# A change to a kernel

A Trainium2 kernel in raw Bass. Each change is traced through the code before it is run; then its result is given, and at the end why.

## The inputs

From the reference program:

~~~python
D_MODEL = 1024
BATCH = 1
SEQ = 1024
DEPTH = 2
CTX_LEN = 256
GRID_W = 64
N_MIXERS = 2
N_HEADS = 16
N_KV_HEADS = 4
HEAD_DIM = D_MODEL // N_HEADS
GROUP = N_HEADS // N_KV_HEADS
Q_WIDTH = N_HEADS * HEAD_DIM
KV_WIDTH = N_KV_HEADS * HEAD_DIM
WINDOW = 128
Q_BLOCK = 128
ROPE_BASE = 10000.0
AXIS_ROT = HEAD_DIM // 2
F_GROUPS = 4
N_EXPERTS = 64
TOP_K = 8
N_EXPERT_GROUPS = 8
TOPK_GROUPS = 4
EXPERT_FF = D_MODEL // 4
SHARED_FF = D_MODEL // 4
ROUTED_SCALE = 2.5
MOE_BLOCK = 128
N_ATTN_LAYERS = (DEPTH + N_MIXERS - 1) // N_MIXERS
N_FNET_LAYERS = DEPTH // N_MIXERS
DEEPNORM_ALPHA = (2.0 * DEPTH) ** 0.25
DEEPNORM_BETA = (8.0 * DEPTH) ** -0.25
LN_EPS = 1e-5
MOD_EPS = 1e-6
kernel_name = "hybrid_swa_fnet_moe_diffusion_trunk"
_drawn_inputs = setup_inputs
def setup_inputs(seed: int = 0) -> dict:
    key = jax.random.key(seed)
    ks = jax.random.split(key, 20)
    f32 = jnp.float32
    D = D_MODEL
    def nrm(k, shape, s):
        return jax.random.normal(k, shape, f32) * s
    qkv_col_scale = jnp.concatenate([jnp.ones((Q_WIDTH + KV_WIDTH,), f32),
                                     jnp.full((KV_WIDTH,), DEEPNORM_BETA, f32)])
    return {
        "x": nrm(ks[0], (BATCH, SEQ, D), 1.0),
        "c": nrm(ks[1], (BATCH, D), 1.0),
        "ctx": nrm(ks[2], (BATCH, CTX_LEN, D), 1.0),
        "c_ctx": nrm(ks[3], (D,), 1.0),
        "w_ada": nrm(ks[4], (DEPTH, D, 6 * D), D ** -0.5),
        "b_ada": nrm(ks[5], (DEPTH, 6 * D), 0.02),
        "ln_g": 1.0 + nrm(ks[6], (DEPTH, 2, D), 0.02),
        "ln_b": nrm(ks[7], (DEPTH, 2, D), 0.02),
        "attn_w_qkv": nrm(ks[8], (N_ATTN_LAYERS, D, Q_WIDTH + 2 * KV_WIDTH), D ** -0.5) * qkv_col_scale,
        "attn_w_o": nrm(ks[9], (N_ATTN_LAYERS, Q_WIDTH, D), Q_WIDTH ** -0.5 * DEEPNORM_BETA),
        "attn_sinks": nrm(ks[10], (N_ATTN_LAYERS, N_HEADS), 0.5),
        "fnet_w": nrm(ks[11], (N_FNET_LAYERS, D, D), D ** -0.5 * DEEPNORM_BETA),
        "router_w": nrm(ks[12], (DEPTH, D, N_EXPERTS), D ** -0.5),
        "router_bias": nrm(ks[13], (DEPTH, N_EXPERTS), 0.01),
        "exp_w_gate": nrm(ks[14], (DEPTH, N_EXPERTS, D, EXPERT_FF), D ** -0.5),
        "exp_w_up": nrm(ks[15], (DEPTH, N_EXPERTS, D, EXPERT_FF), D ** -0.5),
        "exp_w_down": nrm(ks[16], (DEPTH, N_EXPERTS, EXPERT_FF, D), EXPERT_FF ** -0.5 * DEEPNORM_BETA),
        "sh_w_gate": nrm(ks[17], (DEPTH, D, SHARED_FF), D ** -0.5),
        "sh_w_up": nrm(ks[18], (DEPTH, D, SHARED_FF), D ** -0.5),
        "sh_w_down": nrm(ks[19], (DEPTH, SHARED_FF, D), SHARED_FF ** -0.5 * DEEPNORM_BETA),
    }
def setup_inputs(seed=0):
    import zlib
    import numpy as np
    out = dict(_drawn_inputs(seed))
    spreads = {}
    factors = {'attn_sinks': 8.0}
    for name, (base, spread) in spreads.items():
        noise = np.random.default_rng([zlib.crc32(name.encode()), seed]).standard_normal(out[name].shape)
        drawn = base * np.exp(spread * noise) if base else spread * noise
        out[name] = __import__('jax').numpy.asarray(drawn.astype(out[name].dtype))
    for name, factor in factors.items():
        out[name] = (out[name] * factor).astype(out[name].dtype)
    return out
~~~

## The kernel

This version passes the check below. Parts that the changes do not touch are left out, as marked.

~~~python
from contextlib import ExitStack
import numpy as np
import concourse.bass as bass
from concourse import mybir
F32 = mybir.dt.float32
BF16 = mybir.dt.bfloat16
I32 = mybir.dt.int32
U32 = mybir.dt.uint32
ALU = mybir.AluOpType
ACT = mybir.ActivationFunctionType
AX = mybir.AxisListType.X
ds = bass.ds
P = 128
D = 1024
SEQ = 1024
CTX = 256
KT = D // P
NT = SEQ // P
CT = CTX // P
HEADS, KV_HEADS, HD = 16, 4, 64
# ... lines 21 to 27 left out
DEPTH = 2
ALPHA = (2.0 * DEPTH) ** 0.25
LN_EPS, MOD_EPS = 1e-5, 1e-6
FG = 4
FGW = D // FG
RING = 4
# ... lines 34 to 47 left out
YROWS = SEQ + P
DUMMY = SEQ
TABLE = 256
KSLOTS = NT + 2 + CT
CHUNK = 512
class Links:
    def __init__(self, eng, sem, base=0):
        self.eng, self.sem, self.base, self.n = eng, sem, base, 0
# ... lines 56 to 84 left out
    first, last = {}, {}
# ... lines 86 to 102 left out
def constants():
# ... lines 104 to 112 left out
    before = np.where(p[:, None] <= p[None, :], 0, gone)
    after = np.where(p[None, :] <= p[:, None], 0, gone)
    mask = np.stack([before, 0 * before, after], 1)
# ... lines 116 to 135 left out
        turns, _, last = schedule(l)
# ... lines 137 to 140 left out
    return {
# ... lines 142 to 152 left out
        "slots": np.tile((np.arange(9)[:, None] * P + p[None, :]).reshape(1, -1).astype(f), (P, 1)),
# ... lines 154 to 156 left out
def trunk(nc, A, out):
    dram = lambda name, shape, dt=F32: nc.dram_tensor(name, shape, dt).ap()
    q_dram = dram("qT_scratch", [NT, P, KT * P])
    u_dram = dram("u_scratch", [SEQ + P, D])
    y_dram = [dram(f"y_scratch{l}", [2 * YROWS, D]) for l in range(DEPTH)]
# ... lines 162 to 164 left out
    with ExitStack() as whole:
# ... lines 166 to 169 left out
            def sb(name, shape, dt=F32):
                return ctx.enter_context(nc.sbuf_tensor(name + tag, shape, dt))
            def ps(name, shape, dt=F32):
                return ctx.enter_context(nc.psum_tensor(name + tag, shape, dt))
            def sem(name):
                made.append(nc.alloc_semaphore(name + tag))
                return made[-1]
# ... lines 177 to 183 left out
        sb, _, sem = pools(whole)
# ... lines 185 to 190 left out
        shift1, scale1, gate1, shift2, scale2, gate2 = (mod[:, i * D:(i + 1) * D] for i in range(6))
# ... lines 192 to 197 stand in the diff
                sp.dma_start(mod[:, 0:2 * D], acc_dram[:, 0]).then_inc(early_sum_in, 16)
# ... lines 199 to 204 stand in the diff
                        rstd=sb("rstd", [P, 1]), asked=sem("var_ready"), ready=sem("root_ready"))
# ... lines 206 to 233 left out
        def project_qkv(kT, v, modc, mask, sink):
# ... lines 235 to 238 left out
            HALF = WIDE // 2
            LATER = len(ROUNDS) * KT * 2
            with ExitStack() as ctx:
# ... lines 242 to 245 left out
                uT = sb("uT", [P, KT, P])
# ... lines 247 to 252 left out
                spare = sb("ada_w", [P, 3, HALF])
# ... lines 254 to 262 left out
                stage = qk[:, 0:2 * CHUNK].rearrange("p (v c) -> p v c", v=2)
                psT = ps("psT", [P, KT, P])
# ... lines 265 to 279 left out
                own, mod_own, rope_own = sem("ada_own"), sem("mod_own"), sem("rope_own")
                u_done, uT_mm, uT_done = sem("u_done"), sem("uT_mm"), sem("uT_done")
# ... lines 282 to 298 left out
                with nc.Block(no_gpsimd_drain=True) as block:
# ... lines 300 to 362 left out
                    def _(dve):
# ... lines 364 to 392 left out
                        def rotate(s, t):
# ... lines 394 to 402 left out
                            src = qk[:].rearrange("p (h x b c) -> p h x b c", x=2, b=2, c=HD // 4)
# ... lines 404 to 434 left out
                        for s in range(N + 2):
# ... lines 436 to 445 left out
                            if 0 <= s - 2 < N:
                                dve.wait_ge(T_done, s - 1)
                                slot = s - 2 + NT + 2 if s - 2 < CT else s - 2 - CT + 1
# ... lines 449 to 460 left out
                    def _(act):
# ... lines 462 to 472 left out
                        for s in range(N + 2):
                            if 0 <= s - 1 < N:
                                is_ctx = s - 1 < CT
                                act.wait_ge(mm_done, s)
                                slot = s - 1 + NT + 2 if is_ctx else s - 1 - CT + 1
# ... lines 478 to 496 left out
                    def _(pe):
# ... lines 498 to 528 left out
                        for s in range(N + 2):
                            if 0 <= s - 1 < N:
# ... lines 531 to 539 left out
                                for c in (2,) if is_ctx else (2, 0, 1):
                                    if c == 0 and s - 1 > CT:
                                        pe.wait_ge(qk_done, s - 1 - CT)
                                    for k in range(KT):
                                        cols = w_kv[:, k] if c == 2 else w_q[:, k, c * 512:(c + 1) * 512]
# ... lines 545 to 568 left out
        def attend(kT, v, w_o, oT, first_q, mask, sink):
# ... lines 570 to 574 left out
            with ExitStack() as ctx:
# ... lines 576 to 588 left out
                set_up, own = sem("att_set_up"), sem("att_own")
                q_in = [sem(f"q_in{i}") for i in range(2)]
                w_in, zeroed, zero_out = sem("w_o_in"), sem("zero_rows_done"), sem("zero_rows_out")
# ... lines 592 to 605 left out
                def slot(t, j):
# ... lines 607 to 611 left out
                with nc.Block(no_gpsimd_drain=True) as block:
                    @block.sync
                    def _(sp):
                        def load(t):
                            sp.dma_start(qT[:, t % 2].rearrange("p k c -> p (k c)"), q_dram[t]).then_inc(q_in[t % 2], 16)
# ... lines 617 to 815 left out
        def mix(layer, src, w, logits, place, moving, ids, skey, slots, small,
                hot, pad, idx, xg, own_sems, first_mm, yo_out, load_in, load_down, expert):
            with ExitStack() as ctx:
                sb, ps, sem = pools(ctx)
                E, DEEP = EXPERTS, 4
# ... lines 821 to 823 left out
                lnp = sb("lnp1", [P, 2, D])
                u = sb("u2", [P, 2, D])
                uT = sb("u2T", [P, DEEP, KT, P])
# ... lines 827 to 847 left out
                yo = [mod[:, 0:D], old(D)]
# ... lines 849 to 861 left out
                psT = ps("mixT", [P, KT, P])
                psY = ps("mixY", [P, 2, 512])
                psG = ps("mixG", [P, 2, FF])
                psR = ps("mixR", [P, 512])
                psD = ps("mixD", [P, 2, 512])
# ... lines 867 to 869 left out
                own, hown, rown = sem("mix_own"), sem("sh_own"), sem("route_own")
                y_mm, u_done, wd_done = sem("y_mm"), sem("u2_done"), sem("sh_down_gated")
                uT_mm, uT_done, l_mm, l_done = (sem(n) for n in ("u2T_mm", "u2T_done", "l_mm", "l_done"))
                ut_done = sem("u2_blocks_done")
                g_mm, e_done, h_done = (sem(n) for n in ("g_mm", "sh_e_done", "sh_h_done"))
                hT_mm, hT_done, d_mm, yo_done = (sem(n) for n in ("hT_mm", "hT_done", "d_mm", "yo_done"))
# ... lines 876 to 881 left out
                with nc.Block(no_gpsimd_drain=True) as block:
# ... lines 883 to 1111 left out
                    def _(pe):
# ... lines 1113 to 1200 left out
                        for t in range(NT):
                            for _, rr, p, n in pieces(turns[0]):
                                last = pe.matmul(psG[p:p + n, 0, 0:3], hot[:, 0, t, p:p + n], moving[:, t, rr, 0:3],
                                                 start=t == 0, stop=t == NT - 1)
# ... lines 1205 to 1216 stand in the diff
                idx_all = sb("idx_all", [P, TABLE])
                w_all = sb("w_all", [P, TABLE])
# ... lines 1219 to 1233 left out
                psD = ps("exD", [P, 2, 512])
# ... lines 1235 to 1239 left out
                H_mm, hT_done, d_mm, y_done, out_idx = (sem(n) for n in ("H_mm", "ex_hT_done", "ex_d_mm", "ex_y_done", "out_idx"))
                h_own, all_added = sem("ex_h_own"), sem("all_added")
# ... lines 1242 to 1263 left out
                with nc.Block(no_gpsimd_drain=True) as block:
                    @block.sync
                    def _(sp):
# ... lines 1267 to 1272 left out
                        for s in range(RING, E):
# ... lines 1274 to 1276 left out
                            sp.wait_ge(d_mm, last_turn[s - RING] + 2)
                            load_down(sp, ex, s % RING)
                            if s == 40:
                                sp.wait_ge(yo_out[0], 16 * (NT // 2))
# ... lines 1281 to 1287 left out
                        with sp.Fori(0, blocks(sp)) as i:
                            ex, free = row(sp, i, 2, E - 1), row(sp, i, 3, 1023)
                            sp.wait_ge(d_mm, free)
# ... lines 1291 to 1300 stand in the diff
                        pool.iota(ks[:], [[P, 8]], base=0, channel_multiplier=0,
# ... lines 1302 to 1311 left out
                        def add(b, par):
                            pool.wait_ge(y_done, b + 1)
                            pool.wait_ge(out_idx, b + 1)
                            at_least(pool, added, b * 16)
                            if not isinstance(b, int):
                                settle(pool, waited)
                            pool.indirect_dma_start(out=y_dram[layer], out_offset=bass.IndirectOffsetOnAxis(ap=idx_out[:, par:par + 1], axis=0),
                                                    in_=yo[:, par], in_offset=None, compute_op=ALU.add).then_inc(added, 16)
                        for b in range(1, AHEAD):
                            gather(b, b % 2, 2)
                        for par in range(2):
                            pool.wait_ge(yo_out[par], 16 * (NT // 2))
                        gather(AHEAD, AHEAD % 2, 2)
                        for b in range(1, T):
# ... lines 1326 to 1337 stand in the diff
                            after(dve, idx_mm, b, 2)
                            for _, r, start, at, n in turns[b]:
                                last = dve.tensor_tensor(hot[:, par, :, at:at + n], place[:, :, r:r + 1].to_broadcast([P, NT, n]),
                                                         slots[:, start:start + n].unsqueeze(1).to_broadcast([P, NT, n]), ALU.is_equal)
                            last.then_inc(hot_done, 1)
                        def onehot_over(b, g, lag):
                            r, start = row(dve, g, 0, E - 1), row(dve, g, 1, SEQ)
                            after(dve, idx_mm, b, lag)
                            dve.tensor_tensor(hot[:, GP], place[:, :, ds(r, 1)].to_broadcast([P, NT, P]),
                                              slots[:, ds(start, P)].unsqueeze(1).to_broadcast([P, NT, P]),
                                              ALU.is_equal).then_inc(hot_done, 1)
# ... lines 1349 to 1380 left out
                        def hidden_over(b, i):
# ... lines 1382 to 1388 left out
                            dve.tensor_tensor(hid[:, GP].rearrange("t (k p) -> t p k", k=FK),
                                              e[:].rearrange("t (p k) -> t p k", k=FK),
                                              psG[1 - GP][:, 1].rearrange("t (p k) -> t p k", k=FK), ALU.mult).then_inc(h_done, 1)
                        def weigh_over(b, i):
                            dve.wait_ge(left_mm, i + 1)
                            dve.wait_ge(added, b * 16)
# ... lines 1395 to 1401 stand in the diff
                            dve.wait_ge(d_mm, b + 2)
                            at_least(dve, added, before)
                            dve.scalar_tensor_tensor(out=yo[:, par], in0=psD[:].rearrange("p a b -> p (a b)"), scalar=w_all[:, ds(b, 1)], in1=gate2,
                                                     op0=ALU.mult, op1=ALU.mult).then_inc(y_done, 1)
                        def targets(b, par, before):
                            at_least(dve, added, before)
                            j = 8 + (turns[b][1][3] // UNIT if isinstance(b, int) and len(turns[b]) > 1 else 0)
                            dve.scalar_tensor_tensor(out=idx_out[:, par:par + 1], in0=idx_all[:, ds(b, 1)], scalar=2.0, in1=small[:, j:j + 1],
                                                     op0=ALU.mult, op1=ALU.add).then_inc(out_idx, 1)
# ... lines 1411 to 1455 left out
                        for b in range(1, T):
# ... lines 1457 to 1471 left out
                            targets(b - 1, 1 - par, max(0, b - 2) * 16)
                            weigh(b - 1, 1 - par, max(0, b - 2) * 16)
                        targets(T - 1, 1 - GP, (T - 2) * 16)
                        weigh(T - 1, 1 - GP, (T - 2) * 16)
                        with dve.Fori(0, blocks(dve)) as i:
# ... lines 1477 to 1483 stand in the diff
                    def _(act):
# ... lines 1485 to 1493 left out
                        def rows(b, par, lag):
                            rows_read(act, b)
                            after(act, g_mm, b, lag)
                            act.activation(xT[:, par, KT // 2:], psX[:, KT // 2:], ACT.Copy).then_inc(xT_a, 1)
# ... lines 1498 to 1525 left out
                    def _(pe):
# ... lines 1527 to 1628 left out
                        turn_hidden(T - 1, 1 - GP)
                        down(T - 1)
                        with pe.Fori(0, blocks(pe)) as i:
                            gate_up_over(T + i, i)
                            index_over(T + 1 + i, i + 1)
# ... lines 1634 to 1644 stand in the diff
                pairs = sb("pairs", [P, P // 2])
                sm, nmean, ss, rstd = (sb(n, [P, NT]) for n in ("z_sum", "z_nmean", "z_ss", "z_rstd"))
                gain, offset = mod[:, 0:D], mod[:, D:2 * D]
# ... lines 1648 to 1663 stand in the diff
                                load(t + SLOTS + 2)
                            sp.wait_ge(x_done, t + 1)
                            sp.dma_start(out[0, t * P:(t + 1) * P, :], xo[:, t % 2]).then_inc(x_out[t % 2], 16)
                        for par in range(2):
                            sp.wait_ge(x_out[par], 16 * (NT // 2))
# ... lines 1669 to 1706 left out
                    def _(act):
                        for t in range(NT):
# ... lines 1709 to 1711 left out
                            act.activation(dead[:, t % 2], zt, ACT.Copy, accum_out=sm[:, at]).then_inc(sum_own, 1)
                            act.wait_ge(sum_own, t + 1)
                            act.activation(nmean[:, at], sm[:, at], ACT.Copy, scale=-1.0 / D).then_inc(mean_done, 1)
# ... lines 1715 to 1717 left out
                    def _(pe):
                        pe.wait_ge(paired, 1)
                        for t in range(NT):
# ... lines 1721 to 1732 stand in the diff
            WIDE = QUAD * CHUNK
            B = P // QUAD
            E1 = 2 * P + 1
            with ExitStack() as ctx:
                sb, ps, sem = pools(ctx)
                F = sb("f_feat", [P, NT, D])
# ... lines 1739 to 1756 stand in the diff
                banks = ps("f_banks", [P, 8, 512])
                psY, psF = banks[:, 0:2], banks[:, 4:6]
                psC = banks[:, 4].rearrange("p (c q) -> p c q", q=P)
# ... lines 1760 to 1792 stand in the diff
                        sums(2)
                        load(3)
                        for buf, name in ((even_c, "even_c"), (odd_c, "odd_c"), (even_s, "even_s"), (odd_s, "odd_s")):
                            sp.dma_start(buf[:].rearrange("p a b -> p (a b)"), A[name]).then_inc(t_in, 16)
                        for i in range(4, NT):
                            load(i)
                        sp.wait_ge(feat_mm, 2 * NT)
                        sp.dma_start(w_f[:, 0:KT:2], A["fnet_w"][0].rearrange("(g a p) n -> p g a n", a=2, p=P)[:, :, 0]).then_inc(w_in, 16)
                        sp.wait_ge(ny_done, 4)
                        for g in range(FG):
                            sp.wait_ge(upper, g + 1)
                            sp.dma_start(fT[0:1, 2 * g + 1], ny[g:g + 1]).then_inc(ny_out, 16)
                        sp.wait_ge(ny_out, 16 * FG)
                        sp.wait_ge(w_in, 16)
                    @block.gpsimd
                    def _(pool):
# ... lines 1809 to 1825 left out
                        for g in range(FG):
                            pool.indirect_dma_start(out=w_f[:, 2 * g + 1], out_offset=None, in_=A["fnet_w"][0],
                                                    in_offset=bass.IndirectOffsetOnAxis(ap=wrow[:, g:g + 1], axis=0)).then_inc(wx_in, 16)
                        pool.wait_ge(wx_in, 16 * FG)
                    @block.vector
                    def _(dve):
# ... lines 1832 to 1838 stand in the diff
                            dve.wait_ge(u_made, 2 * j + 2)
                            at_least(dve, T_mm, k - 1)
                            tt(pm[:, m], u[:, 2 * j % 3], u[:, (2 * j + 1) % 3], ALU.subtract if m else ALU.add).then_inc(folded, 1)
                        for i, t in enumerate(TURN):
                            link = Links(dve, own, i * 4)
                            after(dve, x_done, i, 1)
                            dve.wait_ge(y_mm, i + 1)
# ... lines 1846 to 1851 left out
                            link(stt(out=z, in0=z, scalar=r["mv"][:, 0:1], in1=lnp[:, 0], op0=ALU.subtract, op1=ALU.mult))
                            if i >= 2:
                                fold(i - 2)
# ... lines 1855 to 1865 stand in the diff
                            Ae, Ao = banks[:, 3 * s, 0:E1], banks[:, 3 * s + 1, 0:FGW]
                            Be, Bo = Bs[:, s, 0], Bs[:, s, 1, 0:FGW]
                            dve.wait_ge(Bs_done, g + 1)
                            dve.wait_ge(A_mm, g + 1)
                            for b, near, far in ((1, pos, neg), (0, neg, pos)):
                                to = fT[:, 2 * g + b]
                                stt(out=to[:, 0:512:2], in0=Be[:, 0:FGW], scalar=near, in1=Ae[:, 0:FGW], op0=ALU.mult, op1=ALU.add)
# ... lines 1873 to 1877 left out
                    def _(act):
# ... lines 1879 to 1903 left out
                        def mean(i):
# ... lines 1905 to 1908 left out
                            act.activation(us, xs, ACT.Copy, accum_out=sm[:, at]).then_inc(u_own, 1)
                            act.wait_ge(u_own, 3 * i + 1)
                            act.activation(nmean[:, at], sm[:, at], ACT.Copy, scale=-1.0 / D).then_inc(u_own, 1)
                            act.wait_ge(u_own, 3 * i + 2)
                            act.activation(us, xs, ACT.Square, bias=nmean[:, at], accum_out=ss[:, at]).then_inc(u_asked, 1)
                        def normal(i):
                            at = slice(i, i + 1)
                            act.wait_ge(u_ready, i + 1)
                            act.activation(nb[:, at], nmean[:, at], ACT.Copy, scale=rstd[:, at]).then_inc(u_own, 1)
                            act.wait_ge(u_own, 3 * i + 3)
                            act.activation(u[:, i % 3], x[:, TURN[i]], ACT.Identity, scale=rstd[:, at], bias=nb[:, at]).then_inc(u_made, 1)
# ... lines 1920 to 1926 stand in the diff
                                act.activation(F[:, k, c * 512:(c + 1) * 512], psF[:, c], ACT.Copy).then_inc(F_done, 1)
# ... lines 1928 to 1951 left out
                        act.activation(ny[:, 0:512:2], ne[:, 0:FGW], ACT.Copy).then_inc(ny_done, 1)
                        act.activation(ny[:, 1:512:2], no, ACT.Copy).then_inc(ny_done, 1)
                        act.activation(ny[:, 512:SEQ:2], ne[:, FGW:0:-1], ACT.Copy).then_inc(ny_done, 1)
                        act.activation(ny[:, 513:SEQ:2], no[:, ::-1], ACT.Copy).then_inc(ny_done, 1)
                        for g in range(FG):
                            act.wait_ge(B_mm, g + 1)
                            at_least(act, used, g - 1)
                            act.activation(Bs[:, g % 2, :, 0:FGW], banks[:, 3 * (g % 2) + 2].rearrange("p (a k) -> p a k", a=2), ACT.Copy).then_inc(Bs_done, 1)
                        act.wait_ge(m_in, 32)
                    @block.tensor
                    def _(pe):
                        def total(i):
# ... lines 1964 to 1974 stand in the diff
                                last = pe.transpose(psC[:, c], first[:, c * P:(c + 1) * P], ident[:])
# ... lines 1976 to 1989 left out
                        def turn(k):
                            pe.wait_ge(folded, k + 1)
                            at_least(pe, uT_done, k)
                            for b in range(KT):
                                last = pe.transpose(psT[:, b], pm[:, k % 2, b * P:(b + 1) * P], ident[:])
                            last.then_inc(T_mm, 1)
                        def features(k):
                            if k == 0:
                                pe.wait_ge(col_done, 2)
                            pe.wait_ge(uT_done, k + 1)
                            for c in range(2):
# ... lines 2001 to 2007 stand in the diff
                        total(0)
# ... lines 2009 to 2034 left out
                        for g in range(FG):
                            s, at = 3 * (g % 2), g * FGW
                            at_least(pe, used, g - 1)
                            for m, table in enumerate((even_s, odd_s)):
                                for j in range(HALF):
                                    last = pe.matmul(banks[:, s + 2, m * FGW:(m + 1) * FGW], F[:, 2 * j + m, at + P:at + FGW], table[:, j],
                                                     start=j == 0, stop=j == HALF - 1)
                            last.then_inc(B_mm, 1)
                            for j in range(HALF):
                                pe.matmul(banks[:, s, 0:E1], F[:, 2 * j, at:at + P], even_c[:, j], start=j == 0, stop=False)
                            for b in range(2):
                                pe.matmul(banks[:, s, 0:1], feat[:, b, 0:P], shiftL[:, 2 * g + b:2 * g + b + 1], start=False, stop=b == 1)
# ... lines 2047 to 2053 stand in the diff
                moving = sb("moving", [P, NT, EXPERTS, 6], BF16)
                ids = sb("ids", [P, EXPERTS], I32)
                skey = sb("sorted_keys", [P, EXPERTS])
                slots = sb("slots", [P, 9 * P])
                small = sb("e_small", [P, 16])
                hot = mod[:, 2 * D:3 * D].bitcast(BF16).rearrange("p (a t c) -> p a t c", a=2, t=NT)
                pad, idx = sb("pad", [P, 2]), sb("idx", [P, 2], U32)
                own_sems = dict(hot_done=sem("hot_done"), idx_own=sem("idx_own"), idx_done=sem("idx_done"))
                first_mm, yo_out = sem("first_idx_mm"), [sem(f"yo_out{i}") for i in range(2)]
                w_in = [sem(f"w_in{i}") for i in range(RING)]
                wd_in = [sem(f"wd_in{i}") for i in range(RING)]
                gate = A["exp_w_gate"][layer].rearrange("e (p k) n -> e p (k n)", k=KT)
                up = A["exp_w_up"][layer].rearrange("e (p k) n -> e p (k n)", k=KT)
                down = A["exp_w_down"][layer].rearrange("e (p k) n -> e p (k n)", k=FK)
                def load_in(sp, ex, r):
                    for j, src in enumerate((gate, up)):
                        sp.dma_start(ring[r][:, j], src[ds(ex, 1)].rearrange("a p n -> (a p) n")).then_inc(w_in[r], 16)
                def load_down(sp, ex, r):
                    sp.dma_start(ring[r][:, 2], down[ds(ex, 1)].rearrange("a p n -> (a p) n")).then_inc(wd_in[r], 16)
                def expert(sp, r):
                    return sp.value_load(ids[0:1, r:r + 1], min_val=0, max_val=EXPERTS - 1)
                src_flat, w_flat = src[:].rearrange("p k s -> p (k s)"), w[:].rearrange("p k d -> p (k d)")
                SLOT = 3 * KT * FF
                xg = src_flat[:, SLOT:].rearrange("p (a d) -> p a d", a=2)
                yo = w_flat[:, SLOT:].rearrange("p (a d) -> p a d", a=2)
                ring = [src_flat[:, 0:SLOT].rearrange("p (j n) -> p j n", j=3), w_flat[:, 0:SLOT].rearrange("p (j n) -> p j n", j=3)]
                mix(layer, src, w[:], logits, place, moving, ids, skey, slots, small,
                    hot, pad, idx, xg, own_sems, first_mm, yo_out, load_in, load_down, expert)
# ... lines 2082 to 2093 stand in the diff
            v = sb("v", [P, KSLOTS, KVW])
# ... lines 2095 to 2109 stand in the diff
    import concourse.bacc as _bacc
    from concourse.bass_utils import run_bass_kernel_spmd as _run
# ... lines 2112 to 2121 left out
~~~

## The check

Each version is built for the chip and then run in the instruction-level simulator with its race detector on. The run must end, and the outputs must be finite and agree with the reference within bounds. A version can fail by a data race, a semaphore race, a deadlock, NaN or inf, wrong values, a read of memory that it has not written, or a refusal by the build. The simulator fills memory that was never written with NaN and refuses most reads of bytes that still belong to an earlier tile. The race detector takes semaphore waits and drains, with what follows from them, as order. Queue order serves between TensorE's matmuls and transposes, except in the row-tile case below; on another engine it does not order a compute instruction's write after an earlier compute instruction's read, whatever the distance. It also counts as data races, when nothing orders them, two engines on one PSUM bank and 32-partition quadrant, reads included; two matmuls from different row tiles of one tiling mode into one bank and quadrant; and two Pool instructions in which different Q7 cores both read or both write the same 16 partitions, the cores being counted from each operand's start partition. A wait on an engine's compute instruction covers its earlier compute instructions. Most reads of SBUF or PSUM bytes last written under another tensor's name are refused, padding included.

## Change 1, to the kernel above

~~~diff
--- before.py
+++ after.py
@@ -192,6 +192,8 @@
         gather_sems = [[sem(f"gathered_l{l}_{i}") for i in range(2)] for l in range(DEPTH)]
         scatter_sems = [sem(f"added_l{l}") for l in range(DEPTH)]
         early_sum_in, early_ln_in = sem("early_sum_in"), sem("early_ln_in")
+        summed_in = [[sem(f"y_in_l{l}_{i}") for i in range(3)] for l in range(DEPTH)]
+        norm_in = sem("norm_rows_in")
         q_out = sem("q_out")
         def fetch_early(sp, layer):
             if layer == 0:
@@ -199,6 +201,17 @@
             else:
                 for j, name in enumerate(("ln_g", "ln_b")):
                     sp.dma_start(mod[:, j * D:(j + 1) * D], A[name][layer, 1:2].to_broadcast([P, D])).then_inc(early_ln_in, 16)
+        def load_sums(sp, layer, t, buf, slot):
+            sp.dma_start(buf, y_dram[layer][2 * t * P:2 * (t + 1) * P].rearrange("(i q) d -> q i d", q=P)
+                         ).then_inc(summed_in[layer][slot], 16)
+        def add_sums(pe, out, pairs, sums, held, t):
+            picks, last = held[:, 1, t * P:(t + 1) * P], None
+            for c in range(2):
+                cols = slice(c * 512, (c + 1) * 512)
+                pe.matmul(out[:, c], picks, held[:, 0, cols], start=True, stop=False)
+                for h in range(2):
+                    last = pe.matmul(out[h * P // 2:(h + 1) * P // 2, c], pairs[:], sums[:, h, cols], start=False, stop=True)
+            return last
         def root(ctx, sem):
             sb, _, _ = pools(ctx)
             return dict(st=sb("bn", [P, 2, 6]), mv=sb("mean_var", [P, 2]), var=sb("var", [P, 1]),
@@ -1205,12 +1218,13 @@
                         last.then_inc(first_mm, 1)
                         down(7)
         def experts(layer, place, moving, ids, skey, ring, slots, small, w_in, wd_in, load_in, load_down, expert, spent,
-                    hot, pad, idx, xg, yo, own_sems, yo_out):
+                    hot, pad, idx, xg, yo, own_sems, yo_out, early_sums, early_tiles, early_norm):
             gathered, added = gather_sems[layer], scatter_sems[layer]
             E = EXPERTS
             turns, first, last_turn = schedule(layer)
             T = len(turns)
             GP, GB = T % 2, T // 2
+            assert GP == 1
             with ExitStack() as ctx:
                 sb, ps, sem = pools(ctx)
                 pick = sb("pick", [P, 6])
@@ -1291,10 +1305,16 @@
                             settle(sp, waited)
                             load_in(sp, ex, E % RING)
                             load_down(sp, ex, E % RING)
+                        sp.wait_ge(d_mm, last_turn[E - RING + 1] + 2)
                         n = blocks(sp)
+                        if layer == 0:
+                            for j, name in enumerate(("ln_g", "ln_b")):
+                                sp.dma_start(early_norm[:, j], A[name][layer, 1:2].to_broadcast([P, D])).then_inc(norm_in, 16)
+                        sp.wait_ge(added, (n + T - 1) * 16)
+                        sp.sem_inc(all_added, 1)
+                        for i, t in enumerate(early_tiles):
+                            load_sums(sp, layer, t, early_sums[i], i)
                         sp.wait_ge(gathered[GP], (GB + 1 + n) * 16)
-                        sp.sem_inc(all_added, 1)
-                        sp.wait_ge(added, (n + T) * 16)
                         sp.sem_inc(all_added, 1)
                     @block.gpsimd
                     def _(pool):
@@ -1326,12 +1346,11 @@
                             if b + AHEAD <= T:
                                 gather(b + AHEAD, (b + AHEAD) % 2, 2)
                             add(b - 1, (b - 1) % 2)
-                        add(T - 1, 1 - GP)
                         pool.wait_ge(table_in, 16)
                         n = blocks(pool)
                         with pool.Fori(0, n) as i:
+                            add(T - 1 + i, 1 - GP)
                             gather(T + 1 + i, GP, 1)
-                            add(T + i, GP)
                     @block.vector
                     def _(dve):
                         def onehot(b, par):
@@ -1395,7 +1414,7 @@
                             for c in range(2):
                                 if c == 1:
                                     dve.wait_ge(d_mm, b + 2)
-                                last = dve.scalar_tensor_tensor(out=yo[:, GP, c * 512:(c + 1) * 512], in0=psD[:, c], scalar=w_all[:, ds(b, 1)],
+                                last = dve.scalar_tensor_tensor(out=yo[:, 1 - GP, c * 512:(c + 1) * 512], in0=psD[:, c], scalar=w_all[:, ds(b, 1)],
                                                                 in1=gate2[:, c * 512:(c + 1) * 512], op0=ALU.mult, op1=ALU.mult)
                             last.then_inc(y_done, 1)
                         def weigh(b, par, before):
@@ -1477,7 +1496,8 @@
                             onehot_over(T + 1 + i, i + 1, 1)
                             hidden_over(T + i, i)
                             indices(T + 1 + i, GP, 1)
-                            targets(T + i, GP, (T + i) * 16)
+                            targets(T + i, 1 - GP, (T + i) * 16)
+                            dve.tensor_scalar(yo[:, GP], slots[:, 0:SEQ], idx_all[:, ds(T + i, 1)], None, ALU.is_equal)
                             weigh_over(T + i, i)
                             rows(T + 1 + i, GP, 1)
                     @block.scalar
@@ -1634,11 +1654,10 @@
                             turn_hidden(T + i, GP)
                             down_over(T + i, i)
                             turn_rows(T + 1 + i, GP, (GB + 2 + i) * 16)
-        def finish(layer):
+        def finish(layer, y, held):
             SLOTS, Z = 3, 3
             with ExitStack() as ctx:
                 sb, ps, sem = pools(ctx)
-                y = sb("y_in", [P, SLOTS, 2, D])
                 z = sb("fz", [P, Z, D])
                 dead = sb("f_dead", [P, 2, D])
                 xo = sb("fx", [P, 2, D])
@@ -1648,16 +1667,15 @@
                 psY = [ps(f"sumY{i}", [P, 2, 512]) for i in range(2)]
                 paired, y_mm, z_done, z_mid, x_done = (sem(n) for n in ("paired", "y_summed", "z_done", "z_mid", "x_done"))
                 sum_own, mean_done, sq_done, p_own, ready = (sem(n) for n in ("z_sum_own", "z_mean_done", "z_sq_done", "z_p_own", "z_ready"))
-                y_in, x_out = [sem(f"y_in{i}") for i in range(SLOTS)], [sem(f"x_out{i}") for i in range(2)]
+                y_in, x_out = summed_in[layer], [sem(f"x_out{i}") for i in range(2)]
                 with nc.Block(no_gpsimd_drain=True) as block:
                     @block.sync
                     def _(sp):
                         def load(t):
                             if t >= SLOTS:
                                 sp.wait_ge(y_mm, t - SLOTS + 1)
-                            sp.dma_start(y[:, t % SLOTS], y_dram[layer][2 * t * P:2 * (t + 1) * P].rearrange("(i q) d -> q i d", q=P)
-                                         ).then_inc(y_in[t % SLOTS], 16)
-                        for t in range(SLOTS + 2):
+                            load_sums(sp, layer, t, y[t % SLOTS], t % SLOTS)
+                        for t in range(SLOTS, SLOTS + 2):
                             load(t)
                         for t in range(NT):
                             if t + SLOTS + 2 < NT:
@@ -1721,12 +1739,8 @@
                             pe.wait_ge(y_in[t % SLOTS], 16 * (t // SLOTS + 1))
                             if t >= 2:
                                 pe.wait_ge(z_done, t - 1)
-                            for c in range(2):
-                                for i in range(2):
-                                    last = pe.matmul(psY[t % 2][i * P // 2:(i + 1) * P // 2, c], pairs[:],
-                                                     y[:, t % SLOTS, i, c * 512:(c + 1) * 512], start=True, stop=True)
-                            last.then_inc(y_mm, 1)
-        def fourier(layer, fT, w_f):
+                            add_sums(pe, psY[t % 2], pairs, y[t % SLOTS], held, t).then_inc(y_mm, 1)
+        def fourier(layer, fT, w_f, y, held, lnp):
             HALF = NT // 2
             TURN = [t for j in range(HALF) for t in (j, j + HALF)]
             QUAD = 4
@@ -1739,18 +1753,17 @@
                 even_c, odd_c, even_s, odd_s = (sb(n, [P, HALF, E1 if n == "even_c" else FGW]) for n in ("even_c", "odd_c", "even_s", "odd_s"))
                 feat, featS = sb("feat", [P, FGW // P, FGW]), sb("feat_scaled", [P, KT, FGW])
                 Bs = sb("f_bs", [P, 2, 2, E1])
-                ny = sb("f_ny", [FG, SEQ])
+                spare = sb("f_ny", [P, SEQ])
+                ny = spare[0:FG]
                 consts = sb("f_consts", [P, 24])
                 wrow = sb("f_wrow", [P, FG], I32)
                 shiftL, scaleT = sb("f_shift", [P, KT]), sb("f_scale", [P, KT])
                 pairs = sb("pairs", [P, P // 2])
                 sm, nmean, ss, rstd, nb = (sb(n, [P, NT]) for n in ("u_sum", "u_nmean", "u_ss", "u_rstd", "u_shift"))
                 r = root(ctx, sem)
-                lnp, z = fT[:, 1:3], fT[:, 3]
-                y = [fT[:, 4:6], fT[:, 6:8], F[:, 6:8]]
-                u, pm = w_f[:, 0:3], w_f[:, 3:5]
-                uT = w_f[:, 5:7].rearrange("p a (k c) -> p a k c", k=KT)
-                stage = w_f[:, 7].rearrange("p (a c) -> p a c", a=2)
+                z, u, pm = fT[:, 3], fT[:, 4:7], F[:, 6:8]
+                uT = [a.rearrange("p (k c) -> p k c", k=KT) for a in (fT[:, 7], spare[:])]
+                stage = Bs[:].rearrange("p a b k -> p (a b k)")[:, 0:D].rearrange("p (a c) -> p a c", a=2)
                 first = F[:, 0, 0:CHUNK]
                 bias_a, bias_b = fT[:, 0], F[:, 1:6].rearrange("p t d -> p (t d)")
                 bias = lambda at, n: bias_a[0:1, at:at + n] if at < D else bias_b[0:1, at - D:at - D + n]
@@ -1760,33 +1773,27 @@
                 psT = banks[:, 2:4].rearrange("p a (k c) -> p (a k) c", c=P)
                 rowacc = [banks[:, 6], banks[:, 7], banks[:, 6]]
                 flat = lambda a: a.rearrange("p a b -> p (a b)")
-                paired, y_mm, ln_in, own, x_done = (sem(n) for n in ("paired", "y_summed", "ln_in", "fin_own", "x_done"))
-                y_in = [sem(f"y_in{i}") for i in range(3)]
+                paired, y_mm, own, x_done = (sem(n) for n in ("paired", "y_summed", "fin_own", "x_done"))
+                y_in, ln_in = summed_in[layer], norm_in
                 acc_in, b_in, c_in, t_in = [early_sum_in, sem("acc_in1"), sem("acc_in2")], sem("ada_b_in"), sem("f_consts_in"), sem("f_tables_in")
                 col_mm, col_done, row_mm, staged, m_out, m_in = (sem(n) for n in ("col_mm", "col_done", "row_mm", "row_staged", "row_out", "row_in"))
                 u_own, u_asked, p_own, u_ready, u_made, last_own = (sem(n) for n in ("u_own", "u_asked", "u_p_own", "u_ready", "u_made", "u_last_own"))
                 folded, T_mm, uT_done, feat_mm, F_done = (sem(n) for n in ("folded", "T_mm", "uT_done", "feat_mm", "F_done"))
                 ny_mm, ny_done, ny_out, B_mm, A_mm, Bs_done, upper, used = (sem(n) for n in (
                     "ny_mm", "ny_done", "ny_out", "B_mm", "A_mm", "Bs_done", "upper_done", "sums_used"))
-                w_in, wx_in = sem("w_fnet_in"), sem("w_fnet_rows_in")
+                w_in, wx_in, edge_done = sem("w_fnet_in"), sem("w_fnet_rows_in"), sem("edge_done")
                 with nc.Block(no_gpsimd_drain=True) as block:
                     @block.sync
                     def _(sp):
                         def load(i):
                             if i >= 3:
                                 sp.wait_ge(y_mm, i - 2)
-                            t = TURN[i]
-                            sp.dma_start(y[i % 3], y_dram[layer][2 * t * P:2 * (t + 1) * P].rearrange("(i q) d -> q i d", q=P)
-                                         ).then_inc(y_in[i % 3], 16)
+                            load_sums(sp, layer, TURN[i], y[i % 3], i % 3)
                         def sums(q):
                             sp.dma_start(mod[:, q * WIDE:(q + 1) * WIDE], acc_dram[:, q]).then_inc(acc_in[q], 16)
-                        load(0)
-                        for j, name in enumerate(("ln_g", "ln_b")):
-                            sp.dma_start(lnp[:, j], A[name][layer, 1:2].to_broadcast([P, D])).then_inc(ln_in, 16)
-                        load(1)
+                        load(2)
                         sp.dma_start(bias_a[0:1], A["b_ada"][layer + 1:layer + 2, 0:D]).then_inc(b_in, 16)
                         sp.dma_start(bias_b[0:1], A["b_ada"][layer + 1:layer + 2, D:]).then_inc(b_in, 16)
-                        load(2)
                         for buf, name in ((feat[:].rearrange("p a b -> p (a b)"), "feat"), (consts[:], "f_consts"), (wrow[:], "f_wrow")):
                             sp.dma_start(buf, A[name]).then_inc(c_in, 16)
                         sums(1)
@@ -1832,7 +1839,6 @@
                         tt, stt = dve.tensor_tensor, dve.scalar_tensor_tensor
                         halved = ident[:].rearrange("p (r j) -> p r j", j=2)
                         tt(pairs[:], halved[:, :, 0], halved[:, :, 1], ALU.add).then_inc(paired, 1)
-                        dve.memset(Bs[:, :, 0, FGW:E1], 0.0)
                         dve.wait_ge(ln_in, 32)
                         def fold(k):
                             j, m = divmod(k, 2)
@@ -1855,11 +1861,14 @@
                             dve.wait_ge(r["ready"], i + 1)
                             stt(out=xs, in0=z, scalar=r["rstd"][:], in1=lnp[:, 1], op0=ALU.mult, op1=ALU.add).then_inc(x_done, 1)
                             assert link.n == 4
+                        dve.wait_ge(m_out, 32)
+                        dve.memset(Bs[:, :, 0, FGW:E1], 0.0).then_inc(edge_done, 1)
                         dve.wait_ge(x_done, NT)
                         link = Links(dve, last_own)
                         normalise(dve, link, r, x[:, TURN[-1]], u[:, (NT - 1) % 3], MOD_EPS, NT + 1).then_inc(u_made, 1)
                         fold(NT - 2)
                         fold(NT - 1)
+                        dve.wait_ge(edge_done, 1)
                         neg, pos = consts[:, 0:1], consts[:, 1:2]
                         for g in range(FG):
                             s = g % 2
@@ -1920,7 +1929,7 @@
                         def turned(k):
                             act.wait_ge(T_mm, k + 1)
                             at_least(act, feat_mm, 2 * (k - 1))
-                            act.activation(uT[:, k % 2], psT, ACT.Copy).then_inc(uT_done, 1)
+                            act.activation(uT[k % 2], psT, ACT.Copy).then_inc(uT_done, 1)
                         def features(k):
                             for c in range(2):
                                 act.wait_ge(feat_mm, 2 * k + c + 1)
@@ -1964,11 +1973,7 @@
                             pe.wait_ge(y_in[i % 3], 16 * (i // 3 + 1))
                             if i >= 1:
                                 pe.wait_ge(own, 4 * (i - 1) + 1)
-                            for c in range(2):
-                                for h in range(2):
-                                    last = pe.matmul(psY[h * P // 2:(h + 1) * P // 2, c], pairs[:],
-                                                     y[i % 3][:, h, c * 512:(c + 1) * 512], start=True, stop=True)
-                            last.then_inc(y_mm, 1)
+                            add_sums(pe, psY, pairs, y[i % 3], held, TURN[i]).then_inc(y_mm, 1)
                         def columns():
                             pe.wait_ge(staged, 1)
                             for c in range(QUAD):
@@ -2001,7 +2006,7 @@
                                 at_least(pe, F_done, 2 * (k - 1) + c + 1)
                                 for g in (2 * c, 2 * c + 1):
                                     for b in range(2):
-                                        last = pe.matmul(psF[:, c, g % 2 * FGW:(g % 2 + 1) * FGW], uT[:, k % 2, 2 * g + b], featS[:, 2 * g + b],
+                                        last = pe.matmul(psF[:, c, g % 2 * FGW:(g % 2 + 1) * FGW], uT[k % 2][:, 2 * g + b], featS[:, 2 * g + b],
                                                          start=b == 0, stop=b == 1)
                                 last.then_inc(feat_mm, 1)
                         pe.wait_ge(paired, 1)
@@ -2047,7 +2052,7 @@
                             for j in range(HALF):
                                 last = pe.matmul(banks[:, s + 1, 0:FGW], F[:, 2 * j + 1, at:at + P], odd_c[:, j], start=j == 0, stop=j == HALF - 1)
                             last.then_inc(A_mm, 1)
-        def moe(layer, src, w, logits, right):
+        def moe(layer, src, w, logits, early_sums, early_tiles, early_norm=None):
             with ExitStack() as ctx:
                 sb, _, sem = pools(ctx)
                 place = sb("place", [P, NT, EXPERTS])
@@ -2082,12 +2087,10 @@
                 more = sb("ring", [P, RING - 2, 3, KT * FF])
                 ring += [more[:, i] for i in range(RING - 2)]
                 experts(layer, place, moving, ids, skey, ring, slots, small, w_in, wd_in, load_in, load_down, expert, logits[:],
-                        hot, pad, idx, xg, yo, own_sems, yo_out)
-                right.close()
+                        hot, pad, idx, xg, yo, own_sems, yo_out, early_sums, early_tiles, early_norm)
         logits = whole.enter_context(nc.sbuf_tensor("logits", [P, NT, EXPERTS], F32))
         def beside(ctx, name, shape):
             return ctx.enter_context(nc.sbuf_tensor(name, shape, F32, side="right"))
-        right = ExitStack()
         with ExitStack() as ctx:
             sb, _, _ = pools(ctx)
             kT = sb("kT", [P, KV_HEADS, KSLOTS * P])
@@ -2095,15 +2098,15 @@
             first_q = sb("first_q", [P, 2 * D])
             mask, sink = sb("mask", [P, 3, P], BF16), sb("sink", [P, HEADS])
             project_qkv(kT, v, first_q, mask, sink)
-            w_o = beside(right, "w_o", [P, KT, D])
-            oT = beside(right, "oT", [P, KT, SEQ])
-            attend(kT, v, w_o, oT, first_q, mask, sink)
-        moe(0, oT, w_o, logits, right)
-        right = ExitStack()
-        w_f, fT = beside(right, "w_fnet", [P, KT, D]), beside(right, "fT", [P, KT, SEQ])
-        fourier(0, fT, w_f)
-        moe(1, fT, w_f, logits, right)
-        finish(1)
+            wide_w = beside(whole, "wide_w", [P, KT, D])
+            wide_t = beside(whole, "wide_t", [P, KT, SEQ])
+            attend(kT, v, wide_w, wide_t, first_q, mask, sink)
+        held = wide_w[:, 6:8]
+        sums = [wide_w[:, 2 * i:2 * i + 2] for i in range(3)]
+        moe(0, wide_t, wide_w, logits, sums[0:2], (0, NT // 2), sums[2])
+        fourier(0, wide_t, wide_w, sums[0:2] + [wide_t[:, 1:3]], held, sums[2])
+        moe(1, wide_t, wide_w, logits, sums, range(3))
+        finish(1, sums, held)
 _INS = ["x", "c", "ctx", "c_ctx", "w_ada", "b_ada", "ln_g", "ln_b", "attn_w_qkv", "attn_w_o", "attn_sinks", "fnet_w",
         "router_w", "router_bias", "exp_w_gate", "exp_w_up", "exp_w_down", "sh_w_gate", "sh_w_up", "sh_w_down"]
 def kernel(**inputs):
~~~

### Trace

1. Hunks in order.
   - New whole-scope semaphores `summed_in[layer][slot]` and `norm_in`, with helpers `load_sums` and `add_sums`.
   - `experts`: `assert GP == 1`. SP waits for ring slot 1, loads LN rows and early sums, and reorders its `all_added` increments. Pool adds `T - 1 + i` and never adds the last block. DVE writes block T+i to `yo[:, 1 - GP]` and a one-hot to `yo[:, GP]`.
   - `finish`: buffers arrive from outside, and loads begin at t = 3.
   - `fourier`: `y`, `held` and `lnp` come from outside. `u`, `pm`, `uT`, `stage` and `ny` move, and the `Bs` memset moves with `edge_done`.
   - `moe` and the driver: `wide_w` and `wide_t` live to the end. `held = wide_w[:, 6:8]` and `sums` are three pairs of rows in `wide_w[:, 0:6]`.

2. Number of adds. The static loop `for b in range(1, T)` adds blocks 0..T-2, which is T-1 adds. The dynamic loop adds T-1+i for i = 0..n-1, reaching T+n-2. The total is T-1+n, matching SP's `sp.wait_ge(added, (n + T - 1) * 16)`. Only block T+n-1 stays out of DRAM. That needs n >= 1, and the value from `blocks` is in lines left out.

3. Can the new Pool order hang?
   - i=0: `add(T-1)` needs `y_done` T and `out_idx` T, both from the static `targets(T - 1, ...)` and `weigh(T - 1, ...)`. `gather(T+1)` follows and needs `indices(T+1)`, which precedes `targets(T)` on DVE.
   - DVE at `targets(T)` wants `added` at T*16, which `add(T-1)` supplies.
   - i=1: `add(T)` needs `y_done` T+1 from `weigh_over(T)` of trip 0. DVE's `rows(T+1)` needs the gather of Pool trip 0, already issued after its add.
   - Last trip i=n-1: DVE wants (T+n-1)*16, exactly the final total. No cycle appears.

4. Buffer reuse in the overflow loop. Block T+i goes to `yo[:, 0]`, last read by the scatter of T-1+i. `dve.wait_ge(added, b * 16)` with b = T+i covers it. `idx_out[:, 0]` is covered by the same count in `targets`. The one-hot goes to `yo[:, 1]`, last scattered as block T-2; T*16 covers that. The next trip's one-hot overwrites this trip's: DVE has then waited on `added`, whose DMA followed Pool's wait on `y_done` of the later `weigh_over`, so the two writes are ordered.

5. The one-hot operand. `slots[:, 0:SEQ]` is [128, 1024] f32 with values 0..1023, and `idx_all[:, ds(T + i, 1)]` is a [128, 1] f32 scalar that `targets` has just read too. Output is f32 SBUF, legal for VectorE. A padding index, which is DUMMY = 1024 or above, matches no column. An overflow block takes one expert column, so no token is met twice. Could a padding row be NaN and enter as 0*NaN? The printed names show zero rows prepared by `zeroed` and `zero_out` for `u_dram`'s extra 128 rows; the fill itself is left out, and nothing printed yields a non-finite row.

6. `add_sums` for tile t. `picks` is `held[:, 1, t*128:(t+1)*128]`, rows are `held[:, 0, cols]`, so each output partition is a token of tile t. The first matmul writes 128 partitions of one bank with `start=True`; the Trainium skill's PSUM page says that clears bits over the whole bank on every written quadrant. The two `pairs` matmuls write partitions 0..63 and 64..127 with `start=False`, so they add. Both contract over all 128 rows, so no second row tile is involved. Bank c=1 opens its own group and leaves c=0 alone.

7. Do early loads trample live weights? Ring slot 1 is `w_flat[:, 0:6144]`, that is `wide_w[:, 0:6]`. With E=64 and RING=4, `last_turn[E - RING + 1]` is expert position 61, and 61%4 = 1: the last user of slot 1. Overflow loads use slot 64%4 = 0, in `wide_t`. The SP wait on `d_mm` with +2 matches the ring-refill wait. `held` occupies columns 6 and 7, disjoint from all three pairs. Pool waited for both `yo_out` before its later adds, so the sums' loads follow all DRAM writers.

8. Load counts in `fourier`. TURN is 0,4,1,5,2,6,3,7; early tiles (0,4) fill slots 0 and 1, then `load(2)` fills slot 2 with tile 1. PE waits 16 on each for i=0..2, then 32. `load(3)` waits for `y_mm` 1. `norm_in` reaches 32 from two DMAs. In `finish`, tiles 0..2 are early, then 3 and 4, then t=0,1,2 load 5, 6, 7. Each semaphore count agrees.

9. New overlays in `fourier`.
   - `pm = F[:, 6:8]`: `F[:, 6]` is written by ACT after `feat_mm` 13, which follows PE's turn 6 reading pm slot 0; no fold 8 exists. `F[:, 7]` is written after turn 7 likewise. `bias_b` ends at F column 5.
   - `uT[1]` is `spare`; `ny` overwrites its first four partitions after Nyquist sums needing every feature, hence after `features(7)`; the exact waits are left out.
   - `fT` columns 1..7 are overwritten only after `A_mm`, later on PE than all features, which follow fold 7. Sums, `u`, `z` and `uT[0]` are finished.
   - `w_f` even columns reload after `feat_mm` 16, later than all reads of `held`, `sums` and `lnp`. The Pool gather into odd columns has its waits left out.

10. `stage` inside `Bs`. `Bs` has 2*2*257 = 1028 columns and stage takes 1024, including edge columns 256 and 770. Would the memset be lost or damage stage? It follows `dve.wait_ge(m_out, 32)`. ACT's `Bs` writes follow `B_mm`, after folds 6 and 7, which DVE issues after that wait, so the row-out DMA is ordered too. `edge_done` is waited before the first `Be` read. The total of `m_out` is left out; `act.wait_ge(m_in, 32)` suggests two transfers.

11. Space and names. `spare` takes 4 KiB per partition, as the [4, 1024] tile did, since the allocator reserves all partitions. `finish` drops 24 KiB and keeps the 64 KiB pair beside small tiles. Every early byte is written and read under `wide_w` or `wide_t`, so no read meets another tensor's name.

12. Forecast. The riskiest new access is the cross-block read of `held`, with the loads over ring slot 1. `assert GP == 1` fixes which half of `held` is which, `added` at (T+i)*16 covers the scatter's read of `yo[:, 0]`, and the `d_mm` wait covers the loads over ring slot 1. What remains open lies in unseen lines: n >= 1, the parity of T, consumers of `all_added`, and the `m_out` total. No printed line fails, so a pass is expected.

Verdict before the run: it passes the check (chance of passing: 77 in 100).

### Result

The version passed the check. It also gave the right result on a Trainium2 chip.

## Why change 1 passed

A near version failed with a data race:

~~~text
RaceCondition: Single-core race (core 0)
READ(f_bs_10) without proper synchronization with prior op WRITE(f_bs_10) which is DVE instruction #1983, but this READ is only synchronized with DVE instructions through #1982.
Prior Instruction I-16711 : DVE Memset wait:S[row_out_10]>=32 out=[dt.float32@f_bs_10_set+256:[[1028, 128], [514, 2]]] mode=Const constant=0 
[cut]
~~~

From that version to this one:

~~~diff
--- before.py
+++ after.py
@@ -1782,5 +1782,5 @@
                 ny_mm, ny_done, ny_out, B_mm, A_mm, Bs_done, upper, used = (sem(n) for n in (
                     "ny_mm", "ny_done", "ny_out", "B_mm", "A_mm", "Bs_done", "upper_done", "sums_used"))
-                w_in, wx_in = sem("w_fnet_in"), sem("w_fnet_rows_in")
+                w_in, wx_in, edge_done = sem("w_fnet_in"), sem("w_fnet_rows_in"), sem("edge_done")
                 with nc.Block(no_gpsimd_drain=True) as block:
                     @block.sync
@@ -1862,4 +1862,6 @@
                             stt(out=xs, in0=z, scalar=r["rstd"][:], in1=lnp[:, 1], op0=ALU.mult, op1=ALU.add).then_inc(x_done, 1)
                             assert link.n == 4
+                        dve.wait_ge(m_out, 32)
+                        dve.memset(Bs[:, :, 0, FGW:E1], 0.0).then_inc(edge_done, 1)
                         dve.wait_ge(x_done, NT)
                         link = Links(dve, last_own)
@@ -1867,6 +1869,5 @@
                         fold(NT - 2)
                         fold(NT - 1)
-                        dve.wait_ge(m_out, 32)
-                        dve.memset(Bs[:, :, 0, FGW:E1], 0.0)
+                        dve.wait_ge(edge_done, 1)
                         neg, pos = consts[:, 0:1], consts[:, 1:2]
                         for g in range(FG):
~~~

The easiest place to break was the edge of `Bs`. `stage` now covers the first 1024 of its 1028 columns, so the zeroing of columns 256 and 770 had to move from the start of DVE's program to after the row transfer. It is now `dve.wait_ge(m_out, 32)`, then `dve.memset(Bs[:, :, 0, FGW:E1], 0.0).then_inc(edge_done, 1)`, and `dve.wait_ge(edge_done, 1)` stands before the final loop.

The near version had the wait and the memset just before that loop, with no increment on the memset and no wait for its completion. Its message names the DVE Memset with `S[row_out_10]>=32`, output `f_bs_10_set+256:[[1028, 128], [514, 2]]`, which is exactly those two columns. The later READ was synchronized only through DVE #1982, one short of memset #1983. The reader is likely one of the `stt` lines on `Be` that reach column 256; those lines are left out.

The rule comes from the message: DVE queue order does not order a read after an earlier DVE write. The Trainium skill's VectorE page agrees that its drain does not make such a read safe without a semaphore, though one intervening op also removed the stale data in its measurement. The near version on a chip: not run.

The repair also moved the `m_out` wait ahead of the last two folds. ACT's `Bs` copies follow `B_mm`, which follows folds 6 and 7, so they now follow that wait too. The memset itself touches columns that ACT's copies do not write, and the message reports no fault from the later place of the wait.

The trace in hindsight. The forecast was right. Step 10 decided it: it put the memset after `m_out`, ACT's writes after the folds, and the `edge_done` wait before the first `Be` read. It did not say that without that wait DVE's own order fails, and step 12 ranked `held` as the riskiest access instead.

Step 8 is false in "then 32": with `16 * (i // 3 + 1)` PE waits 32 for i = 3 to 5 and 48 for i = 6 and 7. The counts still agree, since slots 0 and 1 get three loads each.

The run settles that `m_out` reaches 32 and that GP is 1 (the build assert holds). It shows no fault from padding rows or the Pool gather waits. Steps 2, 5, 9, 10 and 12 rested partly on left-out lines.

To carry over. When a VectorE memset is moved later because its buffer now doubles as staging, check that it follows a wait on the staging transfer, that every other writer of the staged bytes is ordered after that transfer too, and that the memset's own completion is waited on before VectorE reads those bytes.
